# A change to a kernel

A Trainium2 kernel in raw Bass. Each change is traced through the code before it is run; then its result is given, and at the end why.

## The inputs

From the reference program:

~~~python
D_MODEL = 1024
BATCH = 1
SEQ = 256
DEPTH = 2
N_A = DEPTH // 2
N_B = DEPTH - N_A
D_FF = 2816
D_RNN = 1280
N_GATE_BLOCKS = 5
GATE_BW = D_RNN // N_GATE_BLOCKS
CONV_WIDTH = 4
LRU_C = 8.0
N_HEADS = 16
HEAD_DIM = D_MODEL // N_HEADS
DILATION_PAIRS = ((128, 1), (512, 4), (2048, 16))
N_GROUPS = len(DILATION_PAIRS)
DEEPNORM_ALPHA = float((2 * DEPTH) ** 0.25)
DEEPNORM_BETA = float((8 * DEPTH) ** -0.25)
LN_EPS = 1e-5
NEG_INF = -1e30
N_META = 16
CHUNK = 128
PAD = (-N_META) % CHUNK
RET_HEADS = 4
RET_DK = 48
RET_DV = 96
RET_QK = RET_HEADS * RET_DK
RET_W = RET_HEADS * RET_DV
POOL_WINDOWS = (2, 4, 8, 16)
POOL_GROUP = 64
POOL_W = len(POOL_WINDOWS) * POOL_GROUP
FOX_HEADS = 6
FOX_DH = 64
FOX_W = FOX_HEADS * FOX_DH
D_MIX = RET_W + POOL_W + FOX_W
IN_SPLITS = (RET_QK, RET_QK, RET_W, RET_W, POOL_W, FOX_W, FOX_W, FOX_W, FOX_HEADS)
D_IN = sum(IN_SPLITS)
D_FF_2 = -(-8 * D_MODEL // (3 * 256)) * 256
ROPE_BASE = 10000.0
NEG_INF_2 = -1e30
def setup_inputs(seed=0):
    out = dict(first_inputs(seed))
    for name, value in second_inputs(seed + 1).items():
        if name != "x":
            out[name + "_2"] = value
    return out
def setup_inputs(seed=0):
    import zlib
    import numpy as np
    out = dict(_drawn_inputs(seed))
    spreads = {}
    factors = {'rg_conv_b': 5.294,
     'rg_gate_b': 8.0,
     'ln_emb_g_2': 5.212,
     'ln_emb_b_2': 5.05,
     'ret_gn_g_2': 8.0,
     'ln1_g_2': 3.87,
     'ln1_b_2': 3.765,
     'ln2_g_2': 4.111,
     'ln2_b_2': 3.903}
    for name, (base, spread) in spreads.items():
        noise = np.random.default_rng([zlib.crc32(name.encode()), seed]).standard_normal(out[name].shape)
        drawn = base * np.exp(spread * noise) if base else spread * noise
        out[name] = __import__('jax').numpy.asarray(drawn.astype(out[name].dtype))
    for name, factor in factors.items():
        out[name] = (out[name] * factor).astype(out[name].dtype)
    return out
~~~

## The kernel

This version passes the check below. Parts that the changes do not touch are left out, as marked.

~~~python
import numpy as np
import concourse.bass as bass
from concourse import mybir
P = 128
D = 1024
KD = D // P
SEQ = 256
META = 16
TOK = SEQ + META
FF = 2816
KF = FF // P
HALF_F = KF // 2
# ... lines 13 to 18 stand in the diff
PAIRS = HEADS // 2
HD = 64
DILATIONS = ((128, 1), (512, 4), (2048, 16))
SCORES = P + SEQ
RET_HEADS, RET_DK, RET_DV = 4, 48, 96
HALF_DK = RET_DK // 2
POOL_WINDOWS = (2, 4, 8, 16)
POOL_PAD = max(POOL_WINDOWS)
# ... lines 27 to 31 left out
SLOTS = 4
# ... lines 33 to 35 left out
KEY_AT = (0, TOK, TOK + KEY_COLS[1])
KEYS_ALL = sum(KEY_COLS)
FOX_SCORES = P + 2 * P + TOK
MIX_K = RET_HEADS + 2 + 3
WIN_TILES = 22
ROT0, VR0, GATE0, POOL0, FOX0 = 0, 4, 7, 11, 13
N_LN = 11
C_G, C_B = 0, N_LN * KD
C_CW = 2 * N_LN * KD
C_CB = C_CW + CONV * KR
C_GB = C_CB + KR
C_LAM = C_GB + 2 * KR
C_GN = C_LAM + KR
C_PS = C_GN + LAYERS_2 * RET_HEADS
C_BF = C_PS + LAYERS_2 * 2
N_PAR = C_BF + LAYERS_2
# ... lines 52 to 56 left out
B_DEC = B_SIN + TOK
# ... lines 58 to 60 left out
N_B = B_HEAD + RET_HEADS * RET_HEADS
class Stage:
    def __init__(self, name, chunks, tiles, units):
        self.name, self.chunks, self.tiles, self.units = name, chunks, tiles, units
        self.cols = tiles * P
        self.n0 = self.u0 = 0
# ... lines 67 to 74 stand in the diff
        s += [Stage(f"mix{l}", WIN_TILES, KD, WIN_TILES), Stage(f"mixo{l}", KD, MIX_K, KD)] + ffn(4 + l)
    n, u = 0, SLOTS
    for st in s:
        st.n0, st.u0 = n, u
        n += st.chunks
        u += st.units
# ... lines 81 to 84 left out
def build(nc, x_in, meta_in, par_in, con_in, bias_in, con2_in, poolw_in, weights, out):
# ... lines 86 to 89 left out
    by_name = {st.name: st for st in stages}
    first = -(-nc.sbuf_base // 32) * 32
# ... lines 92 to 109 left out
    sq = place("sq", [KD, TOK])
    hhi_at = cursor[0]
    h_hi = place("h_hi", [KF, TOK], fp32r)
    hlo_at = cursor[0]
    h_lo = place("h_lo", [KF, TOK], fp32r)
    con = place("con", [3 * P])
    ident, ones_d, ones_head = con[:, 0:P], con[:, P:2 * P], con[:, 2 * P:3 * P]
    par = place("par", [N_PAR])
    ab = place("ab", [N_LN * KD])
    eps = place("eps", [1])
    sums = place("sums", [2, TOK])
    msq = place("msq", [3])
    var_t = place("var_t", [3])
    std_t = place("std_t", [3])
# ... lines 124 to 128 left out
    spc = place("spc", [KR])
    nspc = place("nspc", [KR])
    lser = place("lser", [5, KR])
    mix_at = cursor[0]
    uc = place("uc", [KR, SEQ])
    dec = place("dec", [KR, SEQ])
    tnh = place("tnh", [KR, SEQ])
    ybr = place("ybr", [KR, SEQ])
# ... lines 137 to 154 left out
    upad = place("upad", [2, CONV - 1 + SEQ])
    a2 = place("a2", [2, SEQ])
# ... lines 157 to 181 left out
    psum = nc.psum_tensor("psum", [P, 8, 512], fp32)
    ps = psum.__enter__()
    sems = []
    def sem(name):
        s = nc.semaphore(name)
        sems.append(s)
        return s.__enter__()
# ... lines 189 to 195 left out
    chunk_used = sem("chunk_used")
    acc_free = sem("acc_free")
# ... lines 198 to 200 left out
    gate_done = sem("gate_done")
    h_hi_done = sem("h_hi_done")
    h_ready = sem("h_ready")
    mean_done = sem("mean_done")
    shift_done = sem("shift_done")
    shifted = sem("shifted")
# ... lines 207 to 213 stand in the diff
    var_ready = sem("var_ready")
    std_done = sem("std_done")
    rstd_done = sem("rstd_done")
    spread = sem("spread")
    xn_done = sem("xn_done")
    y_done = sem("y_done")
    out_landed = sem("out_landed")
    dve_step = sem("dve_step")
    act_step = sem("act_step")
    par_done = sem("par_done")
    ser_e = sem("ser_e")
    spc_done = sem("spc_done")
    u_raw = sem("u_raw")
    pad_zero = sem("pad_zero")
# ... lines 228 to 240 stand in the diff
    biased = sem("biased")
    nmax_done = sem("nmax_done")
    probs = sem("probs")
    probs_ready = sem("probs_ready")
    pT_done = sem("pT_done")
    pT_copied = sem("pT_copied")
# ... lines 247 to 276 left out
    def steps(eng, count, body, start=0, done=0):
        full = (count - AHEAD) // SLOTS
        for s in range(SLOTS * done, SLOTS * start):
            body(s // SLOTS, s % SLOTS)
        if full - start > 1:
            with eng.Fori(start, full) as i:
                for j in range(SLOTS):
                    body(i, j)
        else:
            full = start
        for s in range(SLOTS * full, count):
            body(s // SLOTS, s % SLOTS)
    def at(st, i, j):
        return SLOTS * i + (st.n0 + j), (st.n0 + j) % SLOTS, i + (st.n0 + j) // SLOTS
# ... lines 291 to 300 left out
    norm_no = {name: n for n, (name, _, _) in enumerate(norms)}
    version, versions = {"start": 0}, 1
    for name, _, kind in norms:
# ... lines 304 to 309 left out
    for st in stages:
        x_of[st.name] = version[now]
        if st.name in norm_no:
            now = st.name if st.name in version else "emb"
    tokens = {st.name: SEQ if st.n0 < by_name["mix0"].n0 or st.n0 > by_name["mix1"].n0 else TOK for st in stages}
    h_at = lambda st: META if st.name == "mixo1" else 0
# ... lines 316 to 324 stand in the diff
            n, slot, _ = at(st, i, j)
            if not first:
                sp.wait_ge(w_lo_done, n - SLOTS + 1)
            sp.dma_start(raw[slot][:, 0:st.cols], weights[st.name][SLOTS * i + j]).then_inc(raw_landed[slot], 16)
        for st in stages:
            start = 0
            if st.n0 == 0:
                for j in range(SLOTS):
                    load(st, 0, j, first=True)
                    if j < 2:
                        half = slice(KD // 2 * j, KD // 2 * (j + 1))
                        sp.dma_start(r[:, half, META:TOK], x_in[:, half, :]).then_inc(x_landed[j], 16)
                sp.dma_start(par[:, :], par_in).then_inc(inputs_in, 16)
                sp.dma_start(con[:, :], con_in).then_inc(inputs_in, 16)
# ... lines 339 to 345 stand in the diff
                sp.dma_start(con2[:, :], con2_in).then_inc(con2_landed, 16)
                sp.dma_start(poolw[:, :, :, ], poolw_in).then_inc(con2_landed, 16)
            full = st.chunks // SLOTS
            if full - start > 1:
                with sp.Fori(start, full) as i:
                    for j in range(SLOTS):
# ... lines 352 to 356 left out
        for k in range(KD):
            sp.wait_ge(y_done, KD + k + 1)
            sp.dma_start(out[:, k, :], r[:, k, META:TOK]).then_inc(out_landed, 16)
        sp.wait_ge(out_landed, 16 * KD)
    @block.tensor
    def _(pe):
        def products(slot, tile, hi, lo, bank, T, start, stop, rows=P):
            w = slice(tile * P, (tile + 1) * P)
            nc.tensor.matmul(acc(bank, T), whi[slot][0:rows, w], hi, start=start, stop=False)
            nc.tensor.matmul(acc(bank, T), whi[slot][0:rows, w], lo, start=False, stop=False)
            return nc.tensor.matmul(acc(bank, T), wlo[slot][0:rows, w], hi, start=False, stop=stop)
        def x_tile(k, T):
            return x_hi[:, k, tok0(T):TOK], x_lo[:, k, tok0(T):TOK]
        def from_x(st, i, j, bank, behind):
            T = tokens[st.name]
            n, slot, _ = at(st, i, j)
            pe.wait_ge(acc_free, behind)
            pe.wait_ge(w_lo_done, n + 1)
            for k in range(KD):
                last = products(slot, k, *x_tile(k, T), bank, T, k == 0, k == KD - 1)
            last.then_inc(chunk_used, 1)
        def first_two(st):
            T = tokens[st.name]
            for j in range(2):
                pe.wait_ge(w_lo_done, st.n0 + j + 1)
            for k in range(KD):
                pe.wait_ge(x_ready, KD * x_of[st.name] + k + 1)
                for j in range(2):
                    last = products((st.n0 + j) % SLOTS, k, *x_tile(k, T), j, T, k == 0, k == KD - 1)
                    if k == KD - 1:
                        last.then_inc(chunk_used, 1)
        def all_from_x(st, behind):
            pe.wait_ge(acc_free, st.u0)
            first_two(st)
            for j in range(2, SLOTS):
                from_x(st, 0, j, j, behind(0, j))
            steps(pe, st.chunks, lambda i, j: from_x(st, i, j, j, behind(i, j)), start=1, done=1)
        def from_h(st, i, j, tiles, ready=None, begun=None):
            first = isinstance(i, int) and i == 0
            todo = [k for k in range(tiles) if not (begun and first and j < 2 and k in begun)]
            if len(todo) == tiles:
                pe.wait_ge(acc_free, SLOTS * i + (st.u0 + j - 3))
                pe.wait_ge(w_lo_done, at(st, i, j)[0] + 1)
            for n, k in enumerate(todo):
                if ready and j == 0 and first:
                    ready(k)
                last = h_products(st, i, j, k, len(todo) == tiles and n == 0, n == len(todo) - 1)
            last.then_inc(chunk_used, 1)
            shift(st, i, j)
        def h_products(st, i, j, k, start, stop):
            T = tokens[st.name]
# ... lines 408 to 410 left out
        def begin(st, j, ks):
            pe.wait_ge(acc_free, st.u0)
            pe.wait_ge(w_lo_done, st.n0 + j + 1)
            for n, k in enumerate(ks):
                h_products(st, 0, j, k, n == 0, False)
# ... lines 416 to 418 left out
        def shift(st, i, j):
            if isinstance(i, int) and i == 0 and j == (2 if st.chunks == 2 * KD else 1):
                T = tokens[st.name]
# ... lines 422 to 424 left out
        def ffn(f):
            st = by_name[f"in{f}"]
            all_from_x(st, lambda i, j: 2 * i + (st.u0 + j // 2 - 1))
            so = by_name[f"out{f}"]
            T = tokens[so.name]
            pe.wait_ge(acc_free, so.u0)
            def half(i, j):
                n, slot, _ = at(so, i, j)
                if j % 2 == 0:
                    pe.wait_ge(acc_free, 2 * i + (so.u0 + j // 2 - 1))
                pe.wait_ge(w_lo_done, n + 1)
                for t in range(HALF_F):
                    k = (j % 2) * HALF_F + t
                    if t == 0 or k >= KF - 2:
                        pe.wait_ge(h_ready, h_base[f] + (HALF_F if k == 0 else KF - 2 if t == 0 else k + 1))
                    last = products(slot, t, h_hi[:, k, 0:T], h_lo[:, k, 0:T], j // 2, T, k == 0, k == KF - 1)
                last.then_inc(chunk_used, 1)
                shift(so, i, j)
            steps(pe, so.chunks, half, start=1)
        def layer_norm(name):
            n = norm_no[name]
            T = norms[n][1]
# ... lines 447 to 449 left out
            def means(tile, first=False, last=False):
                return nc.tensor.matmul(acc(4, T), ones_d, tile[:, t], start=first, stop=last)
            def token_means(tile, col, last=False):
                for m, c in enumerate(starts):
                    ins = nc.tensor.matmul(ps[:, 5, col + m:col + m + 1], tile[:, c:c + P], ones_d[:, 0:1],
                                           start=not started, stop=last and m == len(starts) - 1, skip_group_check=True)
# ... lines 456 to 469 stand in the diff
                pe.wait_ge(acc_free, by_name[name].u0 + by_name[name].units)
                means(r[:, KD - 1, :], last=True).then_inc(mean_done, 1)
                token_means(r[:, KD - 1, :], 0)
                pe.wait_ge(sq_done, KD * (n + 1))
                ins = token_means(sq[:, KD - 1, :], 4, True)
            ins.then_inc(stat_done, 1)
            keep_warm(6)
            pe.wait_ge(rstd_done, n + 1)
            for m, c in enumerate(starts):
                ins = nc.tensor.matmul(ps[:, 6, c - starts[0]:c - starts[0] + P], rstd_t[:, m:m + 1].broadcast_to([P, P]),
                                       ident, start=True, stop=True)
# ... lines 481 to 505 stand in the diff
            pe.wait_ge(acc_free, st.u0 + st.units)
            for t in range(2):
                for m in range(KD):
                    last = nc.tensor.transpose(ps[:, 4 + 2 * t + m // 4, (m % 4) * P:(m % 4 + 1) * P],
                                               sq[:, m, t * P:(t + 1) * P], ident)
            last.then_inc(vT_done, 1)
        def attention():
            st = by_name["q"]
            pe.wait_ge(acc_free, st.u0)
# ... lines 515 to 520 left out
            def scores(a):
                hp, rows = a // 2, slice(HD * (a % 2), HD * (a % 2 + 1))
                pe.wait_ge(acc_free, st.u0 + GROUPS * (hp + 1))
# ... lines 524 to 537 left out
            def values(a):
# ... lines 539 to 543 left out
                col = slice(HD * a, HD * (a + 1))
# ... lines 545 to 547 left out
            so, early = by_name["o"], range(PAIRS - 2)
# ... lines 549 to 734 left out
    def _(act):
        own = [0]
        def link(ins):
            own[0] += 1
            ins.then_inc(act_step, 1)
            act.wait_ge(act_step, own[0])
# ... lines 741 to 749 left out
        def round_ahead(st, i, j):
            if st.name in behind_norm and isinstance(i, int) and i == 0:
                if j >= 2:
                    next_chunk(st, i, j)
                n, t = last_norm
                for k in range((0, 0, 3, 6)[j], (0, 3, 6, KD)[j]):
                    nc.scalar.activation(ax[:, k, t], r[:, k, t], ACT.Identity, scale=ALPHA,
                                         bias=ab[:, KD * n + k:KD * n + k + 1]).then_inc(ax_done, 1)
            else:
                next_chunk(st, i, j)
# ... lines 760 to 771 left out
        def parameters():
# ... lines 773 to 777 left out
            nc.scalar.activation(lser[:, 1, :], lser[:, 0, :], ACT.Exp, scale=-1.0).then_inc(ser_e, 1)
            act.wait_ge(par_done, 2)
        def ffn(f):
            st = by_name[f"in{f}"]
            T = tokens[st.name]
            def step(i, j):
                round_ahead(st, i, j)
                if j % 2 == 0:
                    p = 2 * i + j // 2
                    act.wait_ge(chunk_used, SLOTS * i + (st.n0 + j + 1))
                    act.wait_ge(acc_free, 2 * i + (st.u0 + j // 2 - 1))
                    nc.scalar.activation(sgate[:, j // 2, 0:T], acc(j, T), ACT.Silu).then_inc(gate_done, 1)
# ... lines 790 to 792 left out
            so = by_name[f"out{f}"]
            def out_step(i, j):
                round_ahead(so, i, j)
                if j % 2:
                    if isinstance(i, int) and SLOTS * i + j == so.chunks - 1:
                        before_norm(so)
                    square(so, 2 * i, j // 2)
            steps(act, so.chunks, out_step, start=1)
        def square(st, i, j):
            T = tokens[st.name]
            t = slice(tok0(T), TOK)
# ... lines 804 to 810 stand in the diff
        def squares(st):
            def step(i, j):
                m = SLOTS * i + j
                round_ahead(st, i, j)
                if m == st.chunks - 1:
                    before_norm(st)
                if m:
                    square(st, 0, m - 1)
            steps(act, st.chunks, step)
            square(st, 0, st.chunks - 1)
        def layer_norm(name):
            n = norm_no[name]
# ... lines 823 to 832 stand in the diff
            b = lambda k: par[:, C_B + KD * n + k:C_B + KD * n + k + 1]
            for k in range(KD):
                act.wait_ge(xn_done, KD * n + k + 1)
                if kind == "x":
# ... lines 837 to 895 stand in the diff
            for s in range(2 * KD):
                round_ahead(st, s // SLOTS, s % SLOTS)
                act.wait_ge(chunk_used, st.n0 + s + 1)
                dst = kT[:, s, :] if s < KD else sq[:, s - KD, 0:SEQ]
                nc.scalar.activation(dst, acc(s % SLOTS, SEQ), ACT.Copy).then_inc(acc_free, 1)
            act.wait_ge(vT_done, 1)
            for t in range(2):
                for half in range(2):
                    nc.scalar.activation(v_tok[:, t, 512 * half:512 * half + 512], ps[:, 4 + 2 * t + half, :],
                                         ACT.Copy).then_inc(v_copied, 1)
        def attention():
            st = by_name["q"]
            def query(s):
                round_ahead(st, s // SLOTS, s % SLOTS)
                act.wait_ge(chunk_used, st.n0 + s + 1)
# ... lines 911 to 913 left out
                nc.scalar.activation(qT[:, hp % 2, s % GROUPS, :], acc(s % 2, SEQ), ACT.Copy,
                                     scale=float(HD) ** -0.5).then_inc(acc_free, 1)
            def exps(a):
                act.wait_ge(nmax_done, a + 1)
                b = a % 2
                nc.scalar.activation(s_at[:, b, :, 0:P], s_at[:, b, :, 0:P], ACT.Exp,
                                     bias=nmax[:, b, 0:1], accum_out=den[:, b, 0:1])
                nc.scalar.activation(s_at[:, b, :, P:], s_at[:, b, :, P:], ACT.Exp,
                                     bias=nmax[:, b, 1:2], accum_out=den[:, b, 1:2]).then_inc(probs, 1)
# ... lines 923 to 948 left out
        def hybrid(l):
# ... lines 950 to 952 left out
            def tile(s):
                src = acc(s % 2, TOK)
                act.wait_ge(chunk_used, st.n0 + s + 1)
                if s < VR0:
                    dst, scale = rot_in[:, s - ROT0, :], 1.0
# ... lines 958 to 1064 left out
    def _(dve):
        own = [0]
        def link(ins):
            own[0] += 1
            ins.then_inc(dve_step, 1)
            dve.wait_ge(dve_step, own[0])
        V = nc.vector
# ... lines 1072 to 1076 left out
        def rest_ahead(st, i, j):
            if st.name in behind_norm and isinstance(i, int) and i + j == 0:
                return
            a = ahead(st, i, j)
            if a:
                rest_of_chunk(*a)
# ... lines 1083 to 1114 left out
        def ffn(fn):
            st = by_name[f"in{fn}"]
            T = tokens[st.name]
            h0 = h_base[fn]
            def step(i, j):
                rest_ahead(st, i, j)
                if j % 2:
# ... lines 1122 to 1127 left out
                    V.tensor_copy(h_hi[:, p, 0:T], prod[:, b, 0:T]).then_inc(h_hi_done, 1)
                    dve.wait_ge(h_hi_done, 2 * i + (h0 + b + 1))
                    V.tensor_tensor(h_lo[:, p, 0:T], prod[:, b, 0:T], f(h_hi[:, p, 0:T]),
                                    ALU.subtract).then_inc(h_ready, 1)
# ... lines 1132 to 1134 left out
            so = by_name[f"out{fn}"]
# ... lines 1136 to 1144 left out
        def add_tile(st, i, j, bank, chunks_used, scale):
            T = tokens[st.name]
            t = slice(tok0(T), TOK)
            m = i + j
            first = isinstance(i, int) and m == 0
            last = isinstance(i, int) and m == KD - 1
            def less_shift(tile, signal):
                return V.scalar_tensor_tensor(tile, acc(7, T), float(-KD), tile, ALU.mult, ALU.add).then_inc(signal, 1)
            def add_square(late):
# ... lines 1154 to 1162 stand in the diff
                dve.wait_ge(ax_shifted, i + ((KD - 1) * norm_stages.index(st.name) + j))
            if last:
                link(add_square(2))
                add_square(1).then_inc(sums_done, 1)
            elif not first and not (isinstance(i, int) and m == 1):
                add_square(2)
            if last and st.next:
                rest_of_chunk(*ahead(st.next, 0, 0))
            dve.wait_ge(chunk_used, chunks_used)
            V.scalar_tensor_tensor(r[:, m, t], acc(bank, T), scale, ax[:, m, t], ALU.mult, ALU.add).then_inc(acc_free, 1)
            if not first and not last:
                dve.wait_ge(acc_free, i + (st.u0 + j + 1))
                V.tensor_tensor(sums[:, 0, t], sums[:, 0, t], r[:, m, t], ALU.add)
        def add_to_ax(st):
            new_sums(st)
            def step(i, j):
                rest_ahead(st, i, j)
                add_tile(st, SLOTS * i, j, j, SLOTS * i + (st.n0 + j + 1), 1.0)
            steps(dve, st.chunks, step)
        def layer_norm(name):
            n = norm_no[name]
            _, T, kind = norms[n]
# ... lines 1185 to 1221 stand in the diff
                if k < KD:
                    V.scalar_tensor_tensor(r[:, k, t], r[:, k, t], par[:, C_G + KD * n + k:C_G + KD * n + k + 1],
                                           acc(6, T), ALU.mult, ALU.mult).then_inc(xn_done, 1)
                if k and kind == "x":
                    c = C_B + KD * n + k - 1
                    dve.wait_ge(x_hi_done, KD * v + k)
# ... lines 1228 to 1277 stand in the diff
            steps(dve, st.chunks, lambda i, j: rest_ahead(st, i, j), start=1)
        def attention():
            st = by_name["q"]
            def rest(s):
                rest_ahead(st, s // SLOTS, s % SLOTS)
            def bias_max(a):
# ... lines 1284 to 1288 left out
                V.scalar_tensor_tensor(s_at[:, b, :, :], dist[:, :, :], slope, ps[:, 2:2 + GROUPS, 0:SCORES],
                                       ALU.mult, ALU.add).then_inc(biased, 1)
# ... lines 1291 to 1293 left out
            def sum_groups(a):
# ... lines 1295 to 1301 left out
                V.tensor_scalar(s_at[:, b, 0, P:], s_at[:, b, 0, P:], rden[:, b, 1:2], None, ALU.mult).then_inc(probs_ready, 1)
# ... lines 1303 to 1398 left out
            def decay(h):
                n = RET_HEADS * l + h
                dve.wait_ge(ret_s, n + 1)
                if h >= 2:
                    dve.wait_ge(ret_o, n - 1)
                c = B_DEC + h * KEYS_ALL
                V.tensor_tensor(s_fox[:, h % 2, 0:KEY_AT[2]], ps[:, 2 + h % 2, 0:KEY_AT[2]], k2(c, KEY_AT[2]), ALU.mult)
                V.tensor_tensor(s_fox[0:META, h % 2, KEY_AT[2]:KEYS_ALL], ps[0:META, 2 + h % 2, KEY_AT[2]:KEYS_ALL],
                                con2[0:META, c + KEY_AT[2]:c + KEYS_ALL], ALU.mult).then_inc(ret_d, 1)
            out_bank = (4, 5, 6, 7)
            hd = slice(0, RET_DV)
            def centre(h):
                dve.wait_ge(ret_mean, RET_HEADS * l + h + 1)
                V.tensor_tensor(osb[hd, h, :], osb[hd, h, :], ps[hd, out_bank[h], 0:TOK], ALU.subtract).then_inc(ret_xc, 1)
# ... lines 1413 to 1481 left out
def constants():
# ... lines 1483 to 1489 left out
    bias = np.full((P, GROUPS, SCORES), far, np.float32)
# ... lines 1491 to 1505 left out
    for h in range(RET_HEADS):
# ... lines 1507 to 1509 left out
        for k in range(3):
            keys = np.arange(k * P, min((k + 1) * P, TOK))
            away = np.arange(k * P, TOK)[None, :] - keys[:, None]
            decay = np.where(away >= 0, np.exp(log_gamma * np.maximum(away, 0)), 0.0) * RET_DK ** -0.5
            at = B_DEC + h * KEYS_ALL + KEY_AT[k]
# ... lines 1515 to 1523 left out
def chunks(w, halves=1):
    K, M = w.shape
    w = w.reshape(halves, K // halves // P, P, M // P, P).transpose(3, 0, 2, 1, 4)
    return np.ascontiguousarray(w.reshape(M // P * halves, P, K // halves))
# ... lines 1528 to 1530 left out
def hybrid_columns(w):
    parts = np.split(w, np.cumsum([192, 192, 384, 384, 256, 384, 384, 384]), axis=1)
# ... lines 1533 to 1551 left out
def kernel(**inputs):
# ... lines 1553 to 1556 left out
    ffn_in = [paired(*np.split(a["ffn_w_in"][l, i], 2, axis=1)) for l in range(2) for i in range(2)]
    ffn_in += [paired(a["w_ffn1_2"][l], a["w_ffn3_2"][l]) for l in range(LAYERS_2)]
    ffn_out = [a["ffn_w_out"][l, i] for l in range(2) for i in range(2)] + [a["w_ffn2_2"][l] for l in range(LAYERS_2)]
    weights = {}
    for f in range(6):
# ... lines 1562 to 1570 stand in the diff
    weights["q"] = chunks(q.reshape(D, GROUPS * PAIRS * P))
    weights["o"] = chunks(a["attn_w_o"][0])
    for l in range(LAYERS_2):
        weights[f"mix{l}"] = chunks(hybrid_columns(a["w_in_2"][l]))
        weights[f"mixo{l}"] = chunks(hybrid_rows(a["w_out_2"][l]))
# ... lines 1576 to 1580 left out
    par = np.zeros((P, N_PAR), f32)
# ... lines 1582 to 1595 left out
    con, bias, con2 = constants()
# ... lines 1597 to 1607 left out
~~~

## The check

Each version is built for the chip and then run in the instruction-level simulator with its race detector on. The run must end, and the outputs must be finite and agree with the reference within bounds. A version can fail by a data race, a semaphore race, a deadlock, NaN or inf, wrong values, a read of memory that it has not written, or a refusal by the build. The simulator fills memory that was never written with NaN and refuses most reads of bytes that still belong to an earlier tile.

## Change 1, to the kernel above

~~~diff
--- before.py
+++ after.py
@@ -13,6 +13,9 @@
 RNN = 1280
 KR = RNN // P
 GATE_BLOCKS = 5
+RG_ORDER = ([("u", 0), ("u", 1)] + [x for b in range(4) for x in (("u", 2 * b + 2), ("u", 2 * b + 3), ("gate", b))]
+            + [("y", 0), ("gate", 4)] + [("y", m) for m in range(1, KR)])
+H_PARTS = ((0, 5), (5, 8), (8, 9), (9, 10))
 CONV = 4
 HEADS = 16
 GROUPS = 3
@@ -67,8 +70,7 @@
 def plan():
     ffn = lambda f: [Stage(f"in{f}", 2 * KF, KD, KF), Stage(f"out{f}", 2 * KD, HALF_F, KD)]
     s = ffn(0)
-    s += [Stage("rg_u", KR, KD, KR), Stage("rg_gate", GATE_BLOCKS, 8, GATE_BLOCKS),
-          Stage("rg_y", KR, KD, KR), Stage("rg_out", KD, KR, KD)]
+    s += [Stage("rg", len(RG_ORDER), KD, len(RG_ORDER)), Stage("rg_out", KD, KR, KD)]
     s += ffn(1) + [Stage("kv", 2 * KD, KD, 2 * KD)] + ffn(2)
     s += [Stage("q", GROUPS * PAIRS, KD, GROUPS * PAIRS), Stage("o", KD, KD, KD)] + ffn(3)
     for l in range(LAYERS_2):
@@ -207,7 +209,6 @@
     ax_shifted = sem("ax_shifted")
     xc_done = sem("xc_done")
     sums_done = sem("sums_done")
-    emb_sum = sem("emb_sum")
     stat_done = sem("stat_done")
     msq_done = sem("msq_done")
     sq_done = sem("sq_done")
@@ -228,13 +229,15 @@
     conv_done = sem("conv_done")
     u_hi_done = sem("u_hi_done")
     u_ready = sem("u_ready")
-    in_gate = sem("in_gate")
     tanh_done = sem("tanh_done")
     iu_done = sem("iu_done")
     dec_done = sem("dec_done")
     v_arg = sem("v_arg")
     v_root = sem("v_root")
     gelu_done = sem("gelu_done")
+    rg_prod = sem("rg_prod")
+    rg_hi = sem("rg_hi")
+    rg_ready = sem("rg_ready")
     vT_done = sem("vT_done")
     v_copied = sem("v_copied")
     scored = sem("scored")
@@ -316,9 +319,8 @@
     token_starts = lambda T: [tok0(T) + min(t * P, T - P) for t in range(-(-T // P))]
     norm_stages = [x[0] for x in norms if x[0] != "emb"]
     behind_norm = {a.next.name for a in stages if a.name in norm_no and a.next}
-    shifts_before = lambda st: norm_no[st.name] + (KD - 1 if norm_no[st.name] > norm_no["emb"] else 0)
     acc = lambda bank, T: ps[:, bank, 0:T]
-    h_base = [0, KF + KR, 2 * KF + KR, 3 * KF + KR, 4 * KF + KR, 5 * KF + KR]
+    h_base = [KF * f for f in range(6)]
     @block.sync
     def _(sp):
         def load(st, i, j, first=False):
@@ -339,7 +341,7 @@
                 sp.dma_start(r[:, :, 0:META], meta_in).then_inc(inputs_in, 16)
                 start = 1
             if st.name == "in1":
-                sp.wait_ge(h_ready, KF + KR)
+                sp.wait_ge(rg_ready, len(H_PARTS))
                 sp.dma_start(dist[:, :, :], bias_in).then_inc(bias_landed, 16)
             if st.name == "out3":
                 sp.wait_ge(at_ready, PAIRS)
@@ -456,14 +458,15 @@
                     started.append(1)
                 return ins
             if name == "emb":
-                pe.wait_ge(y_done, 1)
-                nc.tensor.matmul(acc(7, T), ones_d, r[:, 0, :], start=True, stop=True).then_inc(shift_done, 1)
-                pe.wait_ge(sums_done, norm_no[name] + 1)
-                means(sums[:, 0, :], True, True).then_inc(mean_done, 1)
-                token_means(sums[:, 0, :], 0)
-                ins = token_means(sums[:, 1, :], 4, True)
+                for k in range(KD):
+                    pe.wait_ge(y_done, k + 1)
+                    ins = means(r[:, k, :], k == 0, k == KD - 1)
+                ins.then_inc(mean_done, 1)
+                for k in range(KD):
+                    pe.wait_ge(sq_done, KD * n + k + 1)
+                    ins = token_means(sq[:, k, :], 4, k == KD - 1)
             else:
-                pe.wait_ge(sums_done, norm_no[name] + 1)
+                pe.wait_ge(sums_done, norm_stages.index(name) + 1)
                 means(sums[:, 0, :], first=True)
                 token_means(sums[:, 0, :], 0)
                 token_means(sums[:, 1, :], 4)
@@ -481,25 +484,36 @@
             ins.then_inc(spread, 1)
             keep_warm(12)
         def recurrent():
-            st = by_name["rg_u"]
-            all_from_x(st, lambda i, j: SLOTS * i + (st.u0 + j - 3))
-            sg = by_name["rg_gate"]
-            for b in range(GATE_BLOCKS):
-                n, slot, _ = at(sg, b // SLOTS, b % SLOTS)
+            st, so = by_name["rg"], by_name["rg_out"]
+            pe.wait_ge(acc_free, st.u0)
+            first_two(st)
+            dense = [s for s, (kind, _) in enumerate(RG_ORDER) if kind != "gate"]
+            for s in range(2, st.chunks):
+                kind, b = RG_ORDER[s]
+                i, j = s // SLOTS, s % SLOTS
+                if kind != "gate":
+                    c = dense.index(s)
+                    from_x(st, i, j, c % 4, st.u0 + (dense[c - 4] + 1 if c >= 4 else 0))
+                    continue
+                n, slot, _ = at(st, i, j)
                 pe.wait_ge(w_lo_done, n + 1)
-                pe.wait_ge(acc_free, sg.u0 + b)
+                if b:
+                    pe.wait_ge(acc_free, st.u0 + RG_ORDER.index(("gate", b - 1)) + 1)
                 pe.wait_ge(u_ready, 2 * b + 2)
                 for m in range(4):
                     for k in range(2):
                         c = KR + 2 * b + k
-                        last = products(slot, 2 * m + k, h_hi[:, c, 0:SEQ], h_lo[:, c, 0:SEQ], m, SEQ, k == 0, k == 1)
+                        last = products(slot, 2 * m + k, h_hi[:, c, 0:SEQ], h_lo[:, c, 0:SEQ], 4 + m, SEQ, k == 0, k == 1)
                 last.then_inc(chunk_used, 1)
-            sy = by_name["rg_y"]
-            pe.wait_ge(acc_free, sy.u0)
-            steps(pe, sy.chunks, lambda i, j: from_x(sy, i, j, j, SLOTS * i + (sy.u0 + j - 3)))
-            so = by_name["rg_out"]
-            pe.wait_ge(acc_free, so.u0)
-            steps(pe, so.chunks, lambda i, j: from_h(so, i, j, KR, ready=lambda k: pe.wait_ge(h_ready, KF + k + 1)))
+            pe.wait_ge(rg_ready, 1)
+            early = range(*H_PARTS[0])
+            begin(so, 0, early)
+            begin(so, 1, early)
+            def ready(k):
+                for n, (first, _) in enumerate(H_PARTS):
+                    if k == first:
+                        pe.wait_ge(rg_ready, n + 1)
+            steps(pe, so.chunks, lambda i, j: from_h(so, i, j, KR, ready=ready, begun=early))
         def keys_values():
             st = by_name["kv"]
             all_from_x(st, lambda i, j: SLOTS * i + (st.u0 + j - 3))
@@ -804,7 +818,7 @@
             if isinstance(i, int) and i + j == 0:
                 return
             if isinstance(i, int) and i + j == 1:
-                act.wait_ge(shifted, shifts_before(st) + 1)
+                act.wait_ge(shifted, norm_stages.index(st.name) + 1)
                 nc.scalar.activation(sq[:, 0, t], r[:, 0, t], ACT.Square).then_inc(sq_done, 1)
             act.wait_ge(acc_free, i + (st.u0 + j + 1))
             nc.scalar.activation(sq[:, i + j, t], r[:, i + j, t], ACT.Square).then_inc(sq_done, 1)
@@ -823,10 +837,18 @@
             _, T, kind = norms[n]
             t = slice(tok0(T), TOK)
             nt = len(token_starts(T))
+            if name == "emb":
+                for k in range(KD):
+                    act.wait_ge(xc_done, 4 * n + k // 2 + 1)
+                    nc.scalar.activation(sq[:, k, :], r[:, k, :], ACT.Square).then_inc(sq_done, 1)
             act.wait_ge(stat_done, n + 1)
-            nc.scalar.activation(msq[:, 0:nt], ps[:, 5, 0:nt], ACT.Square).then_inc(msq_done, 1)
-            act.wait_ge(var_ready, n + 1)
-            nc.scalar.activation(std_t[:, 0:nt], var_t[:, 0:nt], ACT.Sqrt, bias=eps[:, 0:1]).then_inc(std_done, 1)
+            if name == "emb":
+                nc.scalar.activation(std_t[:, 0:nt], ps[:, 5, 4:4 + nt], ACT.Sqrt, bias=eps[:, 0:1]).then_inc(std_done, 1)
+            else:
+                ns = norm_stages.index(name)
+                nc.scalar.activation(msq[:, 0:nt], ps[:, 5, 0:nt], ACT.Square).then_inc(msq_done, 1)
+                act.wait_ge(var_ready, ns + 1)
+                nc.scalar.activation(std_t[:, 0:nt], var_t[:, 0:nt], ACT.Sqrt, bias=eps[:, 0:1]).then_inc(std_done, 1)
             nxt = None if name == "out3" else by_name["out3" if name == "emb" else name].next
             if nxt:
                 round_chunk(*ahead(nxt, 0, 1))
@@ -837,59 +859,70 @@
                     nc.scalar.activation(x_hi[:, k, t], r[:, k, t], ACT.Identity, bias=b(k)).then_inc(x_hi_done, 1)
                 else:
                     nc.scalar.activation(r[:, k, t], r[:, k, t], ACT.Identity, bias=b(k)).then_inc(y_done, 1)
-            if name == "out3":
-                for k in range(KD):
-                    act.wait_ge(shifted, n + 1 + k + 1)
-                    nc.scalar.activation(sq[:, k, :], r[:, k, :], ACT.Square).then_inc(sq_done, 1)
             last_norm[:] = n, t
         def recurrent():
-            st = by_name["rg_u"]
+            st = by_name["rg"]
             col = lambda c, k: par[:, c + k:c + k + 1]
-            for s in range(KR):
+            def round_u(m):
+                act.wait_ge(conv_done, m + 1)
+                nc.scalar.activation(h_hi[:, KR + m, 0:SEQ], uc[:, m, :], ACT.Copy).then_inc(u_hi_done, 1)
+            def decay(m):
+                nc.scalar.activation(tnh[:, m, :], dec[:, m, :], ACT.Tanh, scale=spc[:, m:m + 1]).then_inc(tanh_done, 1)
+                act.wait_ge(tanh_done, m + 1)
+                nc.scalar.activation(dec[:, m, :], dec[:, m, :], ACT.Exp, scale=nspc[:, m:m + 1]).then_inc(dec_done, 1)
+            def gelu(part):
+                first, end = H_PARTS[part]
+                act.wait_ge(acc_free, st.u0 + RG_ORDER.index(("y", end - 1)) + 1)
+                nc.scalar.activation(ybr[:, first:end, :], ybr[:, first:end, :], ACT.Gelu_apprx_tanh).then_inc(gelu_done, 1)
+            def round_result(part):
+                first, end = H_PARTS[part]
+                act.wait_ge(rg_prod, part + 1)
+                nc.scalar.activation(h_hi[:, first:end, 0:SEQ], dec[:, first:end, :], ACT.Copy).then_inc(rg_hi, 1)
+            act.wait_ge(pad_zero, 1)
+            for s, (kind, m) in enumerate(RG_ORDER):
                 round_ahead(st, s // SLOTS, s % SLOTS)
+                if kind == "u" and m:
+                    round_u(m - 1)
+                elif (kind, m) == ("gate", 3):
+                    round_u(KR - 1)
+                elif kind == "y" and 1 <= m <= 5:
+                    if m == 1:
+                        act.wait_ge(spc_done, 1)
+                        act.wait_ge(acc_free, st.u0 + s)
+                    decay(2 * m - 2)
+                    decay(2 * m - 1)
+                elif (kind, m) == ("y", 7):
+                    for half in range(2):
+                        c = slice(5 * half, 5 * half + 5)
+                        act.wait_ge(v_arg, 5 * half + 5)
+                        nc.scalar.activation(tnh[:, c, :], tnh[:, c, :], ACT.Sqrt).then_inc(v_root, 1)
+                elif (kind, m) == ("y", 8):
+                    gelu(0)
+                elif (kind, m) == ("y", 9):
+                    gelu(1)
                 act.wait_ge(chunk_used, st.n0 + s + 1)
-                if s == 0:
-                    act.wait_ge(pad_zero, 1)
-                if s >= 2:
-                    act.wait_ge(conv_done, s - 1)
-                bank = acc(s % SLOTS, SEQ)
-                nc.scalar.activation(upad[:, s % 2, CONV - 1:], bank, ACT.Copy).then_inc(u_raw, 1)
-                nc.scalar.activation(uc[:, s, :], bank, ACT.Identity, scale=col(C_CW, (CONV - 1) * KR + s),
-                                     bias=col(C_CB, s)).then_inc(acc_free, 1)
-            sg = by_name["rg_gate"]
-            act.wait_ge(spc_done, 1)
-            for b in range(GATE_BLOCKS):
-                round_ahead(sg, b // SLOTS, b % SLOTS)
-                act.wait_ge(chunk_used, sg.n0 + b + 1)
-                for d in range(2):
-                    c = 2 * b + d
-                    nc.scalar.activation(dec[:, c, :], acc(d, SEQ), ACT.Sigmoid, bias=col(C_GB, c)).then_inc(act_step, 1)
-                    own[0] += 1
-                for d in range(2):
-                    c = 2 * b + d
-                    last = nc.scalar.activation(ybr[:, c, :], acc(2 + d, SEQ), ACT.Sigmoid, bias=col(C_GB, KR + c))
-                    last.then_inc(acc_free if d else in_gate, 1)
-                act.wait_ge(act_step, own[0])
-                for d in range(2):
-                    c = 2 * b + d
-                    nc.scalar.activation(tnh[:, c, :], dec[:, c, :], ACT.Tanh, scale=spc[:, c:c + 1]).then_inc(tanh_done, 1)
-            sy = by_name["rg_y"]
-            for s in range(KR):
-                round_ahead(sy, s // SLOTS, s % SLOTS)
-                act.wait_ge(tanh_done, s + 1)
-                nc.scalar.activation(dec[:, s, :], dec[:, s, :], ACT.Exp, scale=nspc[:, s:s + 1]).then_inc(dec_done, 1)
-                act.wait_ge(chunk_used, sy.n0 + s + 1)
-                if s % 2 == 0:
-                    act.wait_ge(iu_done, s // 2 + 1)
-                nc.scalar.activation(ybr[:, s, :], acc(s % SLOTS, SEQ), ACT.Copy).then_inc(acc_free, 1)
-            for half in range(2):
-                c = slice(5 * half, 5 * half + 5)
-                act.wait_ge(v_arg, 5 * half + 5)
-                nc.scalar.activation(tnh[:, c, :], tnh[:, c, :], ACT.Sqrt).then_inc(v_root, 1)
-            act.wait_ge(acc_free, sy.u0 + KR)
-            for half in range(2):
-                c = slice(5 * half, 5 * half + 5)
-                nc.scalar.activation(ybr[:, c, :], ybr[:, c, :], ACT.Gelu_apprx_tanh).then_inc(gelu_done, 1)
+                if kind == "u":
+                    bank = acc((m % 4), SEQ)
+                    if m >= 2:
+                        act.wait_ge(conv_done, m - 1)
+                    nc.scalar.activation(upad[:, m % 2, CONV - 1:], bank, ACT.Copy).then_inc(u_raw, 1)
+                    nc.scalar.activation(uc[:, m, :], bank, ACT.Identity, scale=col(C_CW, (CONV - 1) * KR + m),
+                                         bias=col(C_CB, m)).then_inc(acc_free, 1)
+                elif kind == "gate":
+                    for d in range(2):
+                        nc.scalar.activation(dec[:, 2 * m + d, :], acc(4 + d, SEQ), ACT.Sigmoid, bias=col(C_GB, 2 * m + d))
+                    for d in range(2):
+                        last = nc.scalar.activation(ybr[:, 2 * m + d, :], acc(6 + d, SEQ), ACT.Sigmoid,
+                                                    bias=col(C_GB, KR + 2 * m + d))
+                    last.then_inc(acc_free, 1)
+                else:
+                    act.wait_ge(iu_done, m // 2 + 1)
+                    nc.scalar.activation(ybr[:, m, :], acc((KR + m) % 4, SEQ), ACT.Copy).then_inc(acc_free, 1)
+            round_result(0)
+            gelu(2)
+            gelu(3)
+            for part in range(1, len(H_PARTS)):
+                round_result(part)
             squares(by_name["rg_out"])
         def keys_values():
             st = by_name["kv"]
@@ -1154,9 +1187,9 @@
                 dve.wait_ge(sq_done, i + (KD * norm_no[st.name] + j - late + 1))
                 return V.tensor_tensor(sums[:, 1, t], sums[:, 1, t], sq[:, i + (j - late), t], ALU.add)
             if isinstance(i, int) and m == 1:
-                dve.wait_ge(shift_done, norm_no[st.name] + 1)
+                dve.wait_ge(shift_done, norm_stages.index(st.name) + 1)
                 less_shift(r[:, 0, t], shifted)
-                dve.wait_ge(shifted, shifts_before(st) + 1)
+                dve.wait_ge(shifted, norm_stages.index(st.name) + 1)
                 V.tensor_tensor(sums[:, 0, t], sums[:, 0, t], r[:, 0, t], ALU.add)
             if not first:
                 less_shift(ax[:, m, t], ax_shifted)
@@ -1185,37 +1218,27 @@
             t = slice(tok0(T), TOK)
             nt = len(token_starts(T))
             def centre(k):
-                if name == "emb":
-                    dve.wait_ge(sq_done, KD * n + k + 2)
                 mean = acc(4, T).unsqueeze(1).broadcast_to([P, 2, T])
                 V.tensor_tensor(r[:, k:k + 2, t], r[:, k:k + 2, t], mean, ALU.subtract).then_inc(xc_done, 1)
+            dve.wait_ge(mean_done, n + 1)
             if name == "emb":
-                link(V.memset(sums[:, :, :], 0.0))
-                dve.wait_ge(shift_done, n + 1)
-                for k in range(KD):
-                    dve.wait_ge(y_done, k + 1)
-                    V.scalar_tensor_tensor(r[:, k, :], acc(7, T), float(-KD), r[:, k, :], ALU.mult, ALU.add).then_inc(shifted, 1)
-                    if k:
-                        dve.wait_ge(sq_done, KD * n + k)
-                        V.tensor_tensor(sums[:, 1, :], sums[:, 1, :], sq[:, k - 1, :], ALU.add)
-                    dve.wait_ge(shifted, n + k + 1)
-                    V.tensor_tensor(sums[:, 0, :], sums[:, 0, :], r[:, k, :], ALU.add).then_inc(emb_sum, 1)
-                    dve.wait_ge(emb_sum, k + 1)
-                dve.wait_ge(sq_done, KD * (n + 1))
-                V.tensor_tensor(sums[:, 1, :], sums[:, 1, :], sq[:, KD - 1, :], ALU.add).then_inc(sums_done, 1)
-            dve.wait_ge(mean_done, n + 1)
-            centre(0)
-            dve.wait_ge(msq_done, n + 1)
-            V.tensor_tensor(var_t[:, 0:nt], ps[:, 5, 4:4 + nt], msq[:, 0:nt], ALU.subtract).then_inc(var_ready, 1)
+                for k in range(0, KD, 2):
+                    centre(k)
+            else:
+                centre(0)
+                ns = norm_stages.index(name)
+                dve.wait_ge(msq_done, ns + 1)
+                V.tensor_tensor(var_t[:, 0:nt], ps[:, 5, 4:4 + nt], msq[:, 0:nt], ALU.subtract).then_inc(var_ready, 1)
             dve.wait_ge(std_done, n + 1)
             V.reciprocal(rstd_t[:, 0:nt], std_t[:, 0:nt]).then_inc(rstd_done, 1)
-            centre(2)
-            centre(4)
+            if name != "emb":
+                centre(2)
+                centre(4)
             dve.wait_ge(spread, n + 1)
             dve.wait_ge(xc_done, 4 * n + 3)
             v = version.get(name, 0)
             for k in range(KD + 1):
-                if k == 2:
+                if k == 2 and name != "emb":
                     centre(6)
                 if k == 6:
                     dve.wait_ge(xc_done, 4 * n + 4)
@@ -1228,50 +1251,70 @@
                     V.scalar_tensor_tensor(x_lo[:, k - 1, t], r[:, k - 1, t], par[:, c:c + 1], f(x_hi[:, k - 1, t]),
                                            ALU.add, ALU.subtract).then_inc(x_ready, 1)
         def recurrent():
-            st = by_name["rg_u"]
+            st = by_name["rg"]
             V.memset(upad[:, :, 0:CONV - 1], 0.0).then_inc(pad_zero, 1)
-            for s in range(KR):
-                rest_ahead(st, s // SLOTS, s % SLOTS)
-                dve.wait_ge(u_raw, s + 1)
-                dve.wait_ge(acc_free, st.u0 + s + 1)
+            def rest_of_u(m):
+                dve.wait_ge(u_hi_done, m + 1)
+                V.tensor_tensor(h_lo[:, KR + m, 0:SEQ], uc[:, m, :], f(h_hi[:, KR + m, 0:SEQ]), ALU.subtract).then_inc(u_ready, 1)
+            def convolve(m):
+                dve.wait_ge(u_raw, m + 1)
+                dve.wait_ge(acc_free, st.u0 + RG_ORDER.index(("u", m)) + 1)
                 for j in range(CONV - 1):
-                    ins = V.scalar_tensor_tensor(uc[:, s, :], upad[:, s % 2, j:j + SEQ],
-                                                 par[:, C_CW + j * KR + s:C_CW + j * KR + s + 1], uc[:, s, :], ALU.mult, ALU.add)
+                    ins = V.scalar_tensor_tensor(uc[:, m, :], upad[:, m % 2, j:j + SEQ],
+                                                 par[:, C_CW + j * KR + m:C_CW + j * KR + m + 1], uc[:, m, :], ALU.mult, ALU.add)
                     if j < CONV - 2:
                         link(ins)
                 ins.then_inc(conv_done, 1)
-                dve.wait_ge(conv_done, s + 1)
-                V.tensor_copy(h_hi[:, KR + s, 0:SEQ], uc[:, s, :]).then_inc(u_hi_done, 1)
-                dve.wait_ge(u_hi_done, s + 1)
-                V.tensor_tensor(h_lo[:, KR + s, 0:SEQ], uc[:, s, :], f(h_hi[:, KR + s, 0:SEQ]),
-                                ALU.subtract).then_inc(u_ready, 1)
-            sg = by_name["rg_gate"]
-            for b in range(GATE_BLOCKS):
-                rest_ahead(sg, b // SLOTS, b % SLOTS)
-                dve.wait_ge(acc_free, sg.u0 + b + 1)
+            def gate_input(b):
+                dve.wait_ge(acc_free, st.u0 + RG_ORDER.index(("gate", b)) + 1)
                 c = slice(2 * b, 2 * b + 2)
                 V.tensor_tensor(uc[:, c, :], uc[:, c, :], ybr[:, c, :], ALU.mult).then_inc(iu_done, 1)
-            sy = by_name["rg_y"]
-            for s in range(KR):
-                rest_ahead(sy, s // SLOTS, s % SLOTS)
-                dve.wait_ge(dec_done, s + 1)
-                link(V.tensor_tensor(a2[:, s % 2, :], dec[:, s, :], dec[:, s, :], ALU.mult))
-                V.scalar_tensor_tensor(tnh[:, s, :], a2[:, s % 2, :], 1.0, tnh[:, s, :], ALU.add, ALU.mult).then_inc(v_arg, 1)
-            for half in range(2):
+            def root_argument(m):
+                dve.wait_ge(dec_done, m + 1)
+                link(V.tensor_tensor(a2[:, m % 2, :], dec[:, m, :], dec[:, m, :], ALU.mult))
+                V.scalar_tensor_tensor(tnh[:, m, :], a2[:, m % 2, :], 1.0, tnh[:, m, :], ALU.add, ALU.mult).then_inc(v_arg, 1)
+            def scan(half):
                 c = slice(5 * half, 5 * half + 5)
                 dve.wait_ge(v_root, half + 1)
                 link(V.tensor_tensor(uc[:, c, :], uc[:, c, :], tnh[:, c, :], ALU.mult))
-                for s in range(5 * half, 5 * half + 5):
-                    V.tensor_tensor_scan(tnh[:, s, :], dec[:, s, :], uc[:, s, :], 0.0, ALU.mult, ALU.add).then_inc(dve_step, 1)
+                for m in range(5 * half, 5 * half + 5):
+                    V.tensor_tensor_scan(tnh[:, m, :], dec[:, m, :], uc[:, m, :], 0.0, ALU.mult, ALU.add).then_inc(dve_step, 1)
                     own[0] += 1
+            def product(part):
+                c = slice(*H_PARTS[part])
                 dve.wait_ge(dve_step, own[0])
-                dve.wait_ge(gelu_done, half + 1)
-                link(V.tensor_tensor(dec[:, c, :], tnh[:, c, :], ybr[:, c, :], ALU.mult))
-                for s in range(5 * half, 5 * half + 5):
-                    V.tensor_copy(h_hi[:, s, 0:SEQ], dec[:, s, :]).then_inc(h_hi_done, 1)
-                for s in range(5 * half, 5 * half + 5):
-                    dve.wait_ge(h_hi_done, KF + s + 1)
-                    V.tensor_tensor(h_lo[:, s, 0:SEQ], dec[:, s, :], f(h_hi[:, s, 0:SEQ]), ALU.subtract).then_inc(h_ready, 1)
+                dve.wait_ge(gelu_done, part + 1)
+                V.tensor_tensor(dec[:, c, :], tnh[:, c, :], ybr[:, c, :], ALU.mult).then_inc(rg_prod, 1)
+            def rest_of_result(part):
+                first, end = H_PARTS[part]
+                dve.wait_ge(rg_hi, part + 1)
+                V.tensor_tensor(h_lo[:, first:end, 0:SEQ], dec[:, first:end, :], f(h_hi[:, first:end, 0:SEQ]),
+                                ALU.subtract).then_inc(rg_ready, 1)
+            for s, (kind, m) in enumerate(RG_ORDER):
+                rest_ahead(st, s // SLOTS, s % SLOTS)
+                if s and RG_ORDER[s - 1][0] == "gate":
+                    gate_input(RG_ORDER[s - 1][1])
+                if kind == "u":
+                    if m:
+                        rest_of_u(m - 1)
+                    convolve(m)
+                elif (kind, m) == ("gate", 3):
+                    rest_of_u(KR - 1)
+                elif kind == "y" and 1 <= m <= 5:
+                    root_argument(2 * m - 2)
+                    root_argument(2 * m - 1)
+                elif (kind, m) == ("y", 7):
+                    scan(0)
+                elif (kind, m) == ("y", 8):
+                    product(0)
+                    scan(1)
+                elif (kind, m) == ("y", 9):
+                    product(1)
+            rest_of_result(0)
+            product(2)
+            product(3)
+            for part in range(1, len(H_PARTS)):
+                rest_of_result(part)
             add_to_ax(by_name["rg_out"])
         def keys_values():
             st = by_name["kv"]
@@ -1562,9 +1605,10 @@
         weights[f"in{f}"] = chunks(ffn_in[f])
         weights[f"out{f}"] = chunks(ffn_out[f], 2)
     y_cols, u_cols = np.split(a["rg_w_in"][0], 2, axis=1)
-    weights["rg_u"], weights["rg_y"] = chunks(u_cols), chunks(y_cols)
     gate = a["rg_gate_w"][0].reshape(2, GATE_BLOCKS, 2, P, 2, P)
-    weights["rg_gate"] = np.ascontiguousarray(gate.transpose(1, 3, 0, 4, 2, 5).reshape(GATE_BLOCKS, P, 8 * P))
+    gate = gate.transpose(1, 3, 0, 4, 2, 5).reshape(GATE_BLOCKS, P, 8 * P)
+    parts = {"u": chunks(u_cols), "gate": gate, "y": chunks(y_cols)}
+    weights["rg"] = np.stack([parts[kind][m] for kind, m in RG_ORDER])
     weights["rg_out"] = chunks(a["rg_w_out"][0])
     weights["kv"] = chunks(a["kv_w"])
     q = a["attn_w_q"][0].reshape(D, GROUPS, PAIRS, P).transpose(0, 2, 1, 3)
~~~

### Trace

1. Hunks in order.
   - RG_ORDER (25 entries) and H_PARTS are added. The plan merges rg_u, rg_gate and rg_y into "rg".
   - emb_sum and in_gate go; rg_prod, rg_hi and rg_ready come. shifts_before goes and h_base becomes KF*f.
   - SP waits on rg_ready before loading dist.
   - PE emb norm: means of r go straight to bank 4, sq to bank 5. sums_done is counted over norm_stages.
   - PE recurrent: gates in banks 4..7, dense chunks in 0..3, early start of rg_out.
   - ACT: shifted count, emb squares, Sqrt from PSUM, new recurrent.
   - DVE: shift counts, emb centring, new recurrent.
   - Host: weights["rg"] is stacked.

2. Plan and host. The order is u0 u1 u2 u3 g0 u4 u5 g1 u6 u7 g2 u8 u9 g3 y0 g4 y1..y9, with indices g0=4, g1=7, g2=10, g3=13, y0=14, g4=15, y1=16, y9=24. Chunks and units are 25, equal to 10+5+10, so later n0 and u0 do not move. A gate chunk is 8*P = 1024 columns, the same as KD*P, so the stack is uniform.

3. Does PE pick the banks that ACT reads? `c = dense.index(s)` gives c=0..9 for u, 10 for y0 and 19 for y9, in bank c % 4. ACT reads `m % 4` for u and `(KR + m) % 4` for y, which are equal. For y0, c=10 and dense[6]=8, so PE waits for acc_free u0+9, the release of u6 (bank 2). ACT releases every chunk in order, so the count is exact. Gates write 4..7 and ACT reads 4+d and 6+d. The next gate waits for the previous release. Agreed.

4. Can the gate inputs deadlock? g0 needs u_ready 2: rest_of_u(1) runs at DVE s=2, with u_hi_done 2 from ACT at s=2. g3 needs 8: rest_of_u(7) at s=11. g4 needs 10: rest_of_u(9) at s=13, fed by round_u(9) before ACT waits for g3. Each lies before the gate. DVE gate_input(4) runs at s=16, after acc_free for index 15. No cycle follows.

5. Are dec, tnh, ybr and uc ordered?
   - The sigmoids carry no own increment for dec, but at y1 `act.wait_ge(acc_free, st.u0 + s)` with s=16 covers g4. decay then waits tanh_done m+1 before the in-place Exp.
   - y0 waits iu_done 1 before overwriting ybr[0]; y8 waits 5.
   - root_argument(9) is at y5, and Sqrt at y7 waits v_arg 5 and 10.
   - scan(0) waits v_root 1. product(0) waits dve_step and gelu_done 1. gelu(1) covers 5..7 after y7's release, and gelu(2) and gelu(3) come after y9.
   
   The part boundaries match scan halves 0..4 and 5..9.

6. rg_out early start. begin handles k=0..4 for j=0 and 1 after rg_ready 1. from_h then has todo 5..9, and ready waits 2 at k=5, 3 at k=8, 4 at k=9. rest_of_result increments once per part, four in all. SP's wait for 4 follows the last dec reads, since rest_of_result(3) waits rg_hi 4. The counts close.

7. Semaphore bases. emb no longer increments shift_done, sums_done, shifted, msq_done or var_ready, and all shown waits on them use norm_stages.index. mean_done, stat_done, std_done, spread, xc_done (4 per norm) and sq_done (8 per norm) still count emb; its ACT squares give 8. h_ready and h_hi_done lose KR and h_base follows.

8. emb statistics by value. The first token_means call has `start=not started`, which clears bank 5. The other columns find clear bits and overwrite; later k accumulate. ACT takes Sqrt of ps[:, 5, 4:4+nt] plus eps after the mean of centred squares: a correct variance.

9. Who last used bank 4 before the emb means? The new PE code is `pe.wait_ge(y_done, k + 1)` then `means(r[:, k, :], k == 0, ...)`, and means writes `acc(4, T)`. y_done 1..8 come from the preceding norm, out3, in ACT: `act.wait_ge(xn_done, KD * n + k + 1)` then Identity with y_done. The final norm's y_done starts at KD, as the output DMA shows, so the first eight are out3's.

10. The out3 norm on DVE, by trips of its last loop:
    - k=0: scales r[:,0] and increments xn_done.
    - k=1: scales r[:,1].
    - k=2: `if k == 2 and name != "emb": centre(6)` runs, whose `mean = acc(4, T)` reads bank 4 and subtracts it from r[:, 6:8].
    
    So the read of bank 4 comes two tiles after the first xn_done.

11. Does any wait put PE's first emb matmul behind centre(6)? y_done 1 implies only xn_done at k=0. Before it, PE's out3 norm has waits for rstd_done and then issues spread and keep_warm(12). rstd_done precedes centre(2), and spread is PE's own signal. The matmul at k=0 does not wait for y_done 7, which would have implied centre(6). The three unseen lines at the head of PE's layer_norm stand before its helper functions; none of the printed lines adds such a wait.

12. Did the removed code order it? Formerly the y_done 1 matmul went to bank 7, and bank 4 was written only after sums_done, which DVE raised after all of out3's centring. That block and its wait are gone for emb. Now a start=True write to bank 4 (TOK columns) and a DVE read of acc(4, SEQ) are unordered. The twelve warm matmuls give time but no order. The Trainium skill's PSUM page also names a TensorE write and a VectorE read in one bank × quadrant at once as a collision.

13. Other neighbours. In emb itself, centre reads bank 4 after mean_done, and PE's next writes go to bank 5. The gates' banks 4..7 in "rg" follow u_ready, issued by DVE after the out0 norm's reads. Those close.

14. Weighing: the recurrent rewrite and the counters hold. The one open place is bank 4 between out3's centre(6) and the emb means, an access pair with no ordering chain, which a race detector should report whatever the timing. If the overlap were real, values would also go wrong, but the race would be met first.

Verdict before the run: it fails with a data race (chance of passing: 12 in 100).

### Result

The version failed with a data race.

~~~text
PsumBankConflict: PSUM bank conflict (core 0): PE WRITE(psum) and the earlier DVE READ(psum) both use PSUM bank 4, partitions 0-31, and nothing orders them: the earlier instruction is DVE instruction #1140 and engine PE is only synchronized with DVE instructions through #1138.
Prior Instruction I-15523 : DVE TensorTensor out=[dt.float32@r_64_set+1648:[[2176, 128], [272, 2], [1, 256]]] in=[dt.float32@r_64_set+1648:[[2176, 128], [272, 2], [1, 256]], dt.float32@psum_set+2048:[[4096, 128], [0, 2], [1, 256]]] op=AluOpType.subtract  update:S[xc_done]++1
Current Instruction I-6983 :  PE Matmult wait:S[y_done]>=1 out=[dt.float32@psum_set+2048:[[4096, 128], [1, 272]]] in=[dt.float32@r_64_set:[[2176, 128], [1, 272]], dt.float32@con_68_set+128:[[384, 128], [1, 128]]] start_tensor_calc=True stop_tensor_calc=False tile_size=(128, 128) tile_position=(0, 0) 
~~~

## Trying a fix

Step 11 of the trace found this: the reader, DVE #1140, is `out3`'s `centre(6)` on `r_64_set+1648` (6*272+16); PE's `y_done>=1` reaches only #1138. The repair must put PE's first bank 4 write behind that subtraction, which `xc_done` 4*n signals.

~~~diff
--- before.py
+++ after.py
@@ -459,4 +459,5 @@
                 return ins
             if name == "emb":
+                pe.wait_ge(xc_done, 4 * n)
                 for k in range(KD):
                     pe.wait_ge(y_done, k + 1)
~~~

Every norm before `emb` raises `xc_done` four times, so 4*n includes `out3`'s `centre(6)`, the last DVE read of bank 4. That step needs nothing further from PE, so no cycle arises. `emb`'s own increments follow `mean_done`, after the new wait, so the count does not race. Bank 5's earlier readers precede `out3`'s `rstd_done`. The remaining risk is a second fault later in the run or in left-out lines. Chance of passing: 84 in 100.

The patched version passed the check.

The run confirms that ordering PE's first bank 4 write behind `out3`'s centring removes the conflict and that no second fault shows; the patched version was not run on a chip. The patch cures the fault. It gives up only the overlap of the first `emb` mean products with the centring still ahead. By the code, a first wait for `y_done` 3 would also order the pair, since DVE issues `centre(6)` before scaling tile 2; that version was not run.

## Why change 1 failed

By the Trainium skill's PSUM page, a TensorE write and a VectorE read of one bank × quadrant need an ordering. Before the change, the first `y_done` matmul wrote bank 7, and bank 4 waited for `sums_done`, which DVE raised after all of `out3`'s centring.

A chip would be exposed too: on an overlap readers mostly get wrong data, and an early write replaces the mean. Whether the two accesses overlap in time on a chip was not measured.

The trace in hindsight. The verdict and its cause were right. Steps 9 to 12 decided it, and the message bears them out.

Step 11 rested partly on three left-out lines at the head of PE's layer_norm; the message settles that they give no order. Step 8's correct variance also relies on values of `ones_d` that are not printed; the patched version's pass supports it. That pass also supports the closures in steps 2 to 7 and 13, as the patched version differs only by the added wait. The trace named no second fault.

To carry over. When a write to a PSUM bank moves earlier, or moves to another bank, find the last read of that bank by the phase before and check that the first write is ordered behind it; a per-tile semaphore raised midway through the reader's loop does not cover reads issued later in it.
